# A change to a kernel

A Trainium2 kernel in raw Bass. Each change is traced through the code before it is run; then its result is given, and at the end why.

## The inputs

From the reference program:

~~~python
D_MODEL = 1024
BATCH = 1
SEQ = 256
DEPTH = 2
GRID_W = 64
N_BRANCH = 4
BRANCH_W = 256
HEAD_DIM = 64
ATT_HEADS = 4
ATT_KV_HEADS = 2
ATT_BLOCK = 128
ROPE_THETA = 10000.0
QK_EPS = 1e-6
RW_HEADS = 4
RW_DECAY_LORA = 64
RW_A_LORA = 64
RW_G_LORA = 128
RW_GN_EPS = 64e-5
RW_SIZES = (BRANCH_W, BRANCH_W, BRANCH_W, RW_DECAY_LORA, RW_DECAY_LORA, RW_A_LORA, RW_G_LORA)
RW_COLS = sum(RW_SIZES)
S5_GROUP = 16
S5_GROUPS = BRANCH_W // S5_GROUP
S5_STATE = 64
ML_HEADS = 4
ML_CHUNK = 64
ML_CONV_W = 5
IN_SIZES = (ATT_HEADS * HEAD_DIM, ATT_KV_HEADS * HEAD_DIM, ATT_KV_HEADS * HEAD_DIM, RW_COLS, BRANCH_W,
            2 * BRANCH_W, BRANCH_W, 2 * ML_HEADS, 2 * ML_HEADS, BRANCH_W)
IN_COLS = sum(IN_SIZES)
D_FF = 2816
N_EXPERTS = 8
TOP_K = 2
D_FF_EXPERT = 3584
N_DENSE = (DEPTH + 1) // 2
N_MOE = DEPTH // 2
ALPHA = (2 * DEPTH) ** 0.25
BETA = (8 * DEPTH) ** -0.25
LN_EPS = 1e-5
kernel_name = 'hybrid_gated_parallel_encoder'
~~~

The reference program's inputs, by name, type and shape:

~~~text
x: float32 [1, 256, 1024]
w_in: float32 [2, 1024, 2896]
b_in: float32 [2, 2896]
att_gq: float32 [2, 64]
att_gk: float32 [2, 64]
rw_mix: float32 [2, 2, 1088]
rw_w0: float32 [2, 2, 256]
rw_w2: float32 [2, 2, 64, 256]
rw_a0: float32 [2, 256]
rw_a2: float32 [2, 64, 256]
rw_g2: float32 [2, 128, 256]
rw_kk: float32 [2, 256]
rw_ka: float32 [2, 256]
rw_rk: float32 [2, 4, 64]
rw_ln_g: float32 [2, 256]
rw_ln_b: float32 [2, 256]
s5_lam_re: float32 [2, 2, 16, 64]
s5_lam_im: float32 [2, 2, 16, 64]
s5_log_dt: float32 [2, 2, 16]
s5_b_re: float32 [2, 16, 64, 16]
s5_b_im: float32 [2, 16, 64, 16]
s5_c_re: float32 [2, 2, 16, 16, 64]
s5_c_im: float32 [2, 2, 16, 16, 64]
s5_d: float32 [2, 256]
s5_glu_w: float32 [2, 256, 256]
s5_glu_b: float32 [2, 256]
ml_conv_w: float32 [2, 5, 512]
ml_conv_b: float32 [2, 512]
ml_ib: float32 [2, 2, 4]
ml_fb: float32 [2, 2, 4]
w_gate: float32 [2, 4, 1024, 1024]
b_gate: float32 [2, 4, 1024]
w_branch: float32 [2, 4, 256, 1024]
w_out: float32 [2, 1024, 1024]
ln1_g: float32 [2, 1024]
ln1_b: float32 [2, 1024]
ffn_w1: float32 [1, 1024, 2816]
ffn_w3: float32 [1, 1024, 2816]
ffn_w2: float32 [1, 2816, 1024]
moe_router: float32 [1, 1024, 8]
moe_w1: float32 [1, 8, 1024, 3584]
moe_w3: float32 [1, 8, 1024, 3584]
moe_w2: float32 [1, 8, 3584, 1024]
ln2_g: float32 [2, 1024]
ln2_b: float32 [2, 1024]
~~~

## The kernel

This version passes the check below. Parts that the changes do not touch are left out, as marked.

~~~python
from contextlib import ExitStack
import numpy as np
import concourse.bass as bass
from concourse import mybir
from concourse.alu_op_type import AluOpType as ALU
F32 = mybir.dt.float32
I32 = mybir.dt.int32
U32 = mybir.dt.uint32
ACT = mybir.ActivationFunctionType
AX = mybir.AxisListType.X
P = 128
T = 256
TT = T // P
D = 1024
KT = D // P
DEPTH = 2
W = 256
NBR = 4
HD = 64
# ... lines 20 to 22 left out
NE = 8
# ... lines 24 to 26 left out
CAP = 88
# ... lines 28 to 45 left out
STRIP = 64
# ... lines 47 to 124 left out
def encoder(nc, A):
    with ExitStack() as ctx:
        def sb(name, shape, dt=F32):
            return ctx.enter_context(nc.sbuf_tensor(name, shape, dt))
        def sem(name):
            return ctx.enter_context(nc.semaphore(name))
        banks = [ctx.enter_context(nc.psum_tensor(f"bank{i}", [P, 512], F32)) for i in range(8)]
        RB = 6
        ring = sb("ring", [P, RING, UNIT])
        x_tok = sb("x_tok", [P, TT, D])
        xT = sb("xT", [P, KT, T])
# ... lines 136 to 143 left out
        ln_cols = sb("ln_cols", [P, 2 * DEPTH, 2, KT])
# ... lines 145 to 158 left out
        def C(name, k=0, n=None):
            at, m = CO[name]
            return cst[:, at + k:at + (m if n is None else k + n)]
# ... lines 162 to 164 left out
        def M(name, k=0, n=None):
            at, m = PM[name]
            return pm[:, at + k:at + (m if n is None else k + n)]
        ident = C("ident")
        EPS6, EPSG, EPSL, HALFPI = (C("eps", k, 1) for k in range(4))
        S = {n: sem(n) for n in (
            "bank_filled", "act_freed", "dve_freed", "act_step", "dve_step", "x_lo_loaded", "x_hi_loaded", "w0_loaded", "early_loaded", "cst_loaded", "pv_loaded", "pm_loaded", "pv2_loaded", "pm2_loaded",
            "lnp_loaded", "ln_cols_loaded", "xT_ready", "xT_ready_dve", "p_ready", "pads_zeroed", "unit_used", "stored",
            "at_qg", "at_sq", "at_rs", "at_qr", "at_v", "at_max", "at_exp", "at_p", "at_pT", "at_done",
            "rw_params", "rw_scaled", "rw_shift", "rw_th", "rw_tg", "rw_sg", "rw_ta", "rw_tw", "rw_gate", "rw_kk",
            "rw_sq", "rw_ss", "rw_bonus", "rw_V", "rw_cum", "rw_exp", "rw_feat", "rw_tok", "rw_M", "rw_CT", "rw_P",
# ... lines 176 to 194 left out
            def step(ins, name=None, hold=True):
                name = name or own
                inc(ins, name)
                if hold:
                    eng.wait_ge(S[name], issued[name])
# ... lines 200 to 276 left out
        ml_vt = area(16160, TT, 4, HD + 1)
        ml_S = area(13088, 2, 2, T)
        ml_E, ml_W = area(14112, 2, 2, T), area(15136, 2, 2, T)
        ml_h, ml_so, ml_dn = area(17184, TT, W), area(3328, 2, T), area(17696, 8)
        mg_t, mg_t0 = area(18816, 512), area(3840, 512)
        merged = x_tok.rearrange("p a d -> p (a d)").rearrange("p (k t) -> p k t", k=KT)
# ... lines 283 to 299 left out
        ln_bs, ln_mv, ln_rstd = area(11264, TT, 2, 6), area(11288, TT, 2), area(11292, TT)
        ff_sl, ff_h = area(11300, 2, T), area(11812, 4, T)
        xg, xg_next = area(12836, KT, CAP), area(13604, KT, CAP)
        ys_part, x_cols = area(14372, 2 * P), area(14628, TT, 2 * P)
        ys = area(12836, D)
        sel, selw, selwT = area(15396, TT, CAP), area(18640, TT, P), area(15780, T)
        ro = area(16036, 40, 16)
        logitsT = area(16800, T)
        CAPP = 96
        yT = area(17100, 2, KT, CAPP)
        z_sum = xT.rearrange("p k t -> p (k t)").rearrange("p (a d) -> p a d", a=TT)
        nine = [area(16676 + 20 * k, TT, NE + 2) for k in range(3)]
        rank9, choice9, weight9 = (a[:, :, 0:NE + 1] for a in nine)
        def resid(doubled):
            return C("resid", P * doubled, P)
        def wait_xT(eng, call, tt, kt):
            if kt % 4 == 0 and not tt:
                eng.wait_ge(S["xT_ready"], 4 * (call - 1) + kt // 4 + 1)
            elif kt % 2 == 0 and tt:
                name, value = ("xT_ready", 4 * (call - 1) + 3) if kt < 4 else ("xT_ready_dve", 2 * (call - 1) + 1)
                eng.wait_ge(S[name], value + kt % 4 // 2)
        FILL_GATES = {0: (0, 3), 1: (1, 0), 2: (1, 1), 3: (1, 2), 4: (1, 3)}
        ROWS_LEVEL, TOKENS_LEVEL = 3, (1, 2)
        S5_BU_AT, S5_READ_AT, S5_ANGLE_AT = 1, {6: 0, 8: 1, 10: 2}, {1: 0, 3: 1, 5: 2, 7: 3}
        S5_TABLES_AT, S5_WEIGHTS_AT = (4, 7, 12), 16
        BRANCH_DONE = [("at_done", 4), ("rw_done", 1), ("s5_done", 1), ("ml_done", 1)]
        FINAL_BANK = (4, 5, 7, 3)
        BLOCKS = EX_STEPS // EX_RING
        HIDDEN_BANK, HIDDEN_LAST = (0, 1, 0, 1, 0, 1, 4), (3, 3, 2, 2, 2, 2, 7)
        ACTIVE_H = ff_h.rearrange("p a b -> p (a b)")[:, 0:EX_RING * CAP].rearrange("p (a b) -> p a b", a=EX_RING)
        ex_slot, ex_loaded = [], []
        for m in range(EX_RING):
            if m < len(extra):
                ex_slot.append(extra[m])
# ... lines 334 to 339 left out
        def _(pe):
            releases = {}
            def open_bank(name, release, count=None, bank=None):
                n = len(jobs)
                releases[release] = count or releases.get(release, 0) + 1
                if bank is None:
# ... lines 346 to 348 left out
                job_at[name] = n % RB if bank is None else bank
                unfilled.append(name)
                return banks[job_at[name]]
# ... lines 352 to 361 left out
            def transposed_x(call, ready, beside):
                for tt in range(TT):
                    for hf in range(2):
                        ready(tt, hf)
                        if tt and hf:
                            b = open_bank(("xT", call, tt, hf), "xT_ready_dve", 2 * call)
                        else:
                            b = open_bank(("xT", call, tt, hf), "xT_ready", 4 * (call - 1) + (4 if tt else hf + 1))
                        for k in range(4):
                            last = nc.tensor.transpose(b[:, k * P:(k + 1) * P],
                                                       x_tok[:, tt, (4 * hf + k) * P:(4 * hf + k + 1) * P], ident)
                        fill(last, ("xT", call, tt, hf))
                    if tt == 0:
                        beside(0, range(0, 4))
                beside(0, range(4, KT))
                beside(1, range(KT))
            def project_first(tt, kts):
                w = unit_wait(pe, ("in", 1, 0))
                if tt == 0 and kts[0] == 0:
                    open_bank(("in", 1, 0), "p_ready", bank=6)
                for kt in kts:
                    wait_xT(pe, 2, tt, kt)
                    for j in range(2):
                        last = mm(banks[6][:, j * T + tt * P:j * T + (tt + 1) * P], w[:, j, kt * P:(kt + 1) * P],
                                  xT[:, kt, tt * P:(tt + 1) * P], start=(tt == kt == j == 0), stop=(kt == KT - 1),
                                  skip_group_check=True)
# ... lines 388 to 390 left out
            def hidden_first(tt, kts):
                u0 = first_ff[0]
                for i in range(2):
                    if tt == 0 and kts[0] == 0:
                        pe.wait_ge(slot_loaded[i], 16 * slot_uses(u0 + i))
                    for g in range(2):
                        for kt in kts:
                            if i == g == 0:
                                wait_xT(pe, 1, tt, kt)
                            last = mm(banks[6 + i][:, g * T + tt * P:g * T + (tt + 1) * P],
                                      ring[:, i, (g * KT + kt) * P:(g * KT + kt + 1) * P],
                                      xT[:, kt, tt * P:(tt + 1) * P], start=(tt == kt == g == 0), stop=(kt == KT - 1),
                                      skip_group_check=True)
                    if tt:
                        last.then_inc(S["h_filled"], 1)
            def route_first(tt, kts):
                if tt == 0 and kts[0] == 0:
# ... lines 408 to 421 stand in the diff
                for k, (j0, n) in list(enumerate(IN_UNITS))[L:]:
                    if j:
                        w = unit_wait(pe, ("in", L, k))
                    else:
                        pe.wait_ge(S["w0_loaded"], 16)
                        w = stream[units["in", L, k]][2]
                    for i in range(n):
# ... lines 429 to 432 left out
                        for kt in range(KT):
                            if j == 0 and kt % 4 == 0:
                                pe.wait_ge(S[("x_lo_loaded", "x_hi_loaded")[kt // 4]], 16)
                            last = mm(b[:, (j % 2) * T:(j % 2 + 1) * T], w[:, i, kt * P:(kt + 1) * P], xT[:, kt, :],
                                      start=(kt == 0), stop=(kt == KT - 1))
# ... lines 438 to 449 left out
            def head_means(L):
                pe.wait_ge(S["at_sq"], L + 1)
                b = open_bank(("ms", L, 0), "act_freed")
                fill(mm(b[:, :], C("mean64"), at_sq[:, 0:2, :].rearrange("p a b -> p (a b)"), start=True, stop=True))
                b = open_bank(("ms", L, 1), "act_freed")
                fill(mm(b[:, 0:T], C("mean64"), at_sq[:, 2, :], start=True, stop=True))
            def rotations(L):
                pe.wait_ge(S["at_qg"], L + 1)
                b = open_bank(("rot", L, 0), "dve_freed")
                fill(mm(b[:, :], C("rot"), at_qg[:, 0:2, :].rearrange("p a b -> p (a b)"), start=True, stop=True))
                b = open_bank(("rot", L, 1), "dve_freed")
                fill(mm(b[:, 0:T], C("rot"), at_qg[:, 2, :], start=True, stop=True))
                b = open_bank(("v", L), "at_v")
                for tt in range(TT):
# ... lines 464 to 639 left out
            def s5_read(L, n):
                d, half = n // 2, n % 2
# ... lines 642 to 644 left out
                for k in range(4):
                    for i in range(4):
                        col = (0, 1, 2, 2)[k]
                        last = mm(banks[6 + half][32 * i:32 * i + 32, 0:T],
                                  s5_cc[:, col, (d * S5T + half * 4 + i) * 32:(d * S5T + half * 4 + i + 1) * 32],
                                  s5_pr[k][:, i, :], start=(d == 0 and k == 0), stop=(d == 1 and k == 3),
                                  skip_group_check=True)
# ... lines 652 to 745 left out
            def out_projection(L):
# ... lines 747 to 751 left out
                for u in range(4):
# ... lines 753 to 756 left out
                    for c, k in order:
                        kt = 2 * u + c
                        last = mm(b[k][:, :], merged[:, kt, (k // 2) * P:(k // 2 + 1) * P],
                                  w[:, c, (k % 2) * 512:(k % 2 + 1) * 512], start=False, stop=(kt == KT - 1),
                                  skip_group_check=True)
                        if kt == KT - 1:
# ... lines 763 to 769 left out
            def h_products(w, bank):
                for g in range(2):
                    for kt in range(KT):
                        last = mm(bank[:, g * T:(g + 1) * T], w[:, (g * KT + kt) * P:(g * KT + kt + 1) * P],
                                  xT[:, kt, :], start=(kt == 0), stop=(kt == KT - 1))
                last.then_inc(S["h_filled"], 1)
            def dense():
# ... lines 777 to 780 left out
                def hidden(s, i):
                    pe.wait_ge(slot_loaded[i], 16 * (u0 // RING + 1) + (s - i) * 4)
                    pe.wait_ge(S["h_ready"], s - 1)
                    h_products(ring[:, i, :], banks[6 + i % 2])
                def down(s, i, last_step=False):
                    pe.wait_ge(S["h_ready"], s + 1)
                    for k in range(4):
                        last = mm(banks[2 + k][:, :], ff_h[:, i, (k // 2) * P:(k // 2 + 1) * P],
                                  ring[:, i, 2 * D + (k % 2) * 512:2 * D + (k % 2 + 1) * 512],
                                  start=False, stop=last_step, skip_group_check=True)
# ... lines 791 to 794 left out
                for k in range(4):
                    residual(banks[2 + k], k // 2, k % 2, False)
                down(0, 0)
                with pe.Fori(0, FF_STEPS - 2, 4) as s:
                    for i in range(4):
                        hidden(s + i + 2, (i + 2) % 4)
                        down(s + i + 1, (i + 1) % 4)
                down(FF_STEPS - 1, (FF_STEPS - 1) % 4, True)
                issued["unit_used"] += FF_STEPS
# ... lines 804 to 811 stand in the diff
                mm(b[:, NE:2 * NE], C("ones"), ro[:, 0, 0:NE], start=True, stop=False)
# ... lines 813 to 818 stand in the diff
                pe.wait_ge(S["sel_ready"], 1)
                for g in range(2):
                    for k in range(4):
# ... lines 822 to 830 stand in the diff
                    return last
                def turn(bank, at, src):
                    for c in range(0, P, STRIP):
                        last = mm(bank[c:c + STRIP, at:at + P], src[:, c:c + STRIP], ident, start=True, stop=True)
                    return last
                def block(it, at, n):
                    loads = pe.snap(at * 16)
                    steps = pe.snap(at * EX_RING)
                    def hidden(s):
# ... lines 840 to 842 left out
                        strips(ex_slot[s], xg, banks[HIDDEN_BANK[s]], n)
                    def down(s):
                        pe.wait_ge(S["h_ready"], steps + (h0 + s + 1))
                        for dt in range(KT):
                            for c in range(0, P, STRIP):
                                o = 2 * D + dt * P + c
                                last = mm(banks[2 + dt // 4][c:c + STRIP, dt % 4 * CAP:dt % 4 * CAP + n],
                                          ex_slot[s][:, o:o + STRIP], ACTIVE_H[:, s, 0:n],
                                          start=(s == 0 and dt % 4 == 0), stop=(s == EX_RING - 1),
                                          skip_group_check=True)
# ... lines 853 to 856 left out
                    pe.wait_ge(S["y_part"], at + 1)
# ... lines 858 to 864 left out
                    pe.wait_ge(S["sel_ready"], it + 2)
                    pe.wait_ge(S["xs_staged"], at + 1)
                    for i in range(2):
                        last = gather(banks[7], i * CAP, lambda tt, c: x_cols[:, tt, i * P + c:i * P + c + STRIP])
# ... lines 869 to 871 left out
                    for tt in range(TT):
                        for c in range(0, P, STRIP):
                            last = mm(banks[5][c:c + STRIP, tt * 2 * P:(tt + 1) * 2 * P],
                                      selwT[0:CAP, tt * P + c:tt * P + c + STRIP], ys_part[0:CAP, :], start=True,
# ... lines 876 to 878 left out
                def turn_selw(n):
                    pe.wait_ge(S["sel_ready"], n)
                    for tt in range(TT):
                        last = turn(banks[6], tt * P, selw[:, tt, :])
# ... lines 883 to 887 left out
                            turn_selw(it + 1)
                            with pe.Fori(0, BLOCKS) as b:
                                block(it, pe.snap(it * BLOCKS + b), PLACES[first])
                turn_selw(passes * NE + 1)
# ... lines 892 to 904 stand in the diff
                                  ys[0:CAP, hf * 512:(hf + 1) * 512], start=False, stop=True, skip_group_check=True)
                    last.then_inc(S["sc_filled"], 1)
            def gather(bank, at, cols):
                for tt in range(TT):
                    for c in range(0, P, STRIP):
                        last = mm(bank[c:c + STRIP, at:at + CAP], cols(tt, c), sel[:, tt, :], start=(tt == 0),
                                  stop=(tt == 1), skip_group_check=True)
                return last
            def strips(w, rhs, bank, n):
                for g in range(2):
                    for kt in range(KT):
                        for c in range(0, P, STRIP):
                            at = (g * KT + kt) * P + c
                            last = mm(bank[c:c + STRIP, g * CAP:g * CAP + n], w[:, at:at + STRIP], rhs[:, kt, 0:n],
                                      start=(kt == 0), stop=(kt == KT - 1), skip_group_check=True)
                last.then_inc(S["h_filled"], 1)
            for L in range(DEPTH):
# ... lines 922 to 930 left out
                transposed_x(2 * L + 1, lambda tt, hf: pe.wait_ge(S["ln_z"], 4 * L + 2 * tt + hf + 1),
                             (hidden_first, route_first)[L])
                if L == 0:
                    dense()
                    assert len(jobs) % RB == 0
                    transposed_x(2, lambda tt, hf: pe.wait_ge(S["ln_z2"], 2 * tt + hf + 1), project_first)
                else:
                    router()
                    experts()
        def bank_of(eng, key):
            eng.wait_ge(S["bank_filled"], filled_at[key])
            return banks[job_at[key]]
        def two(b):
            return b[:, :].rearrange("p (a b) -> p a b", a=2)
        def flat(a):
            return a.rearrange("p a b -> p (a b)")
        @block.scalar
# ... lines 948 to 957 stand in the diff
                        if k == 3 or (tt and k == 1):
                            step(ins, "xT_ready", hold=False)
            def gate(L, br, k):
                b = bank_of(act, ("gate", L, br, k))
# ... lines 962 to 964 left out
                for q in range(2):
                    ins = f(gate_chunk(br, k)[:, q * T:(q + 1) * T], two(b)[:, q, :], ACT.Tanh, scale=0.5,
                            bias=small[:, 64 + 8 * br + 2 * k + q:65 + 8 * br + 2 * k + q])
                step(ins, "mg_gate", hold=False)
            def project(L):
                act.wait_ge(S["pads_zeroed"], L + 1)
                s5_phases(L, 0)
                for k in range((NTILE + 1) // 2):
                    b = bank_of(act, ("in", L, k))
                    for q in range(2):
                        j = 2 * k + q
                        if j < NTILE:
                            ins = f(proj[:, j, 2:2 + T], two(b)[:, q, :], ACT.Identity, bias=V("b_in", j))
# ... lines 978 to 989 left out
            def attention(L):
                act.wait_ge(S["at_qr"], L + 1)
                act.wait_ge(S["rw_params"], L + 1)
                for j in range(9):
                    ins = f(rw_sh[:, j, :], proj[:, R0 + j, 2:2 + T], ACT.Identity, scale=small[:, 32 + j:33 + j])
                step(ins, "rw_scaled")
                for n in range(4):
                    b = bank_of(act, ("score", L, n))
                    act.wait_ge(S["at_max"], 4 * L + n + 1)
                    for tt in range(TT):
                        ins = f(at_p[:, n, tt, :], two(b)[:, tt, :], ACT.Exp, bias=small[:, 4 * n + tt:4 * n + tt + 1],
                                scale=HD ** -0.5, accum_out=small[:, 4 * n + 2 + tt:4 * n + 3 + tt])
# ... lines 1002 to 1040 left out
            def rwkv(L):
# ... lines 1042 to 1051 left out
                for d in range(2):
                    b = bank_of(act, ("rww", L, d))
                    for q in range(2):
                        ins = f(rw_cex[:, 2 * d + q, :], two(b)[:, q, :], ACT.Tanh, scale=0.5,
                                bias=small[:, 50 + 2 * d + q:51 + 2 * d + q])
# ... lines 1057 to 1106 left out
            def s5_angles(L, n):
# ... lines 1108 to 1112 left out
                step(f(flat(s5_sin[n % 2]), flat(s5_fr), ACT.Sin, scale=6.2831850), "s5_sin")
            def s5_end(L):
# ... lines 1115 to 1117 left out
                step(f(flat(at_rs[:, 0:2, :]), b[:, :], ACT.Ln, bias=EPS6), "act_freed")
                b = bank_of(act, ("ms", L, 1))
                step(f(at_rs[:, 2, :], b[:, 0:T], ACT.Ln, bias=EPS6), "act_freed")
                step(f(flat(at_rs), flat(at_rs), ACT.Exp, scale=-0.5), "at_rs")
# ... lines 1122 to 1124 left out
                step(f(flat(s5_g), flat(s5_g), ACT.Tanh, scale=0.7978845608028654), "s5_th")
                gate(L, 2, 1)
                b = bank_of(act, ("glu", L))
                for k in range(2):
                    ins = f(s5_u[:, k, :], two(b)[:, k, :], ACT.Tanh, scale=0.25, bias=small[:, 56 + k:57 + k])
                step(ins, "s5_glu")
            def mlstm(L):
# ... lines 1132 to 1134 left out
                for tt in range(TT):
# ... lines 1136 to 1139 left out
                step(f(flat(rw_q), b[:, :], ACT.Ln, bias=EPSG), "act_freed")
                step(f(flat(rw_q), flat(rw_q), ACT.Exp, scale=-0.5), "rw_rs")
                def scaled(h):
# ... lines 1143 to 1145 left out
                    step(f(ml_S[:, h % 2, :, :], two(b), ACT.Copy, scale=1.0 / 32), "ml_S", hold=False)
# ... lines 1147 to 1157 left out
                    gate(L, 3, h + 1)
                    weights(h + 2)
                gate(L, 3, 3)
            def norm(k, scale):
# ... lines 1162 to 1173 stand in the diff
                    act.wait_ge(S["h_ready"], before + (s - 1))
                f(ff_sl[:, i % 2, 0:n], bank[:, 0:n], ACT.Silu).then_inc(S["h_silu"], 1)
            def dense():
                for s in range(2):
                    gate_hidden(s, s, T, banks[6 + s], first=True)
                for s in range(2, FF_STEPS):
                    gate_hidden(s, s, T, banks[6 + s % 2])
                    if s == S5_TABLES_AT[0]:
                        act.wait_ge(S["pv2_loaded"], 16)
                        s5_tables(1, 0)
# ... lines 1184 to 1189 stand in the diff
                        .then_inc(S["z_init"], 1)
                act.wait_ge(S["passes_ready"], 1)
                passes = act.value_load(n_pass[0:1, 0:1], min_val=1, max_val=4)
                h0 = FF_STEPS
                with act.Fori(0, passes) as ps:
                    for e in range(NE):
# ... lines 1196 to 1198 left out
                        for s in range(EX_STEPS):
                            b = s // EX_RING
                            if s % EX_RING == 0:
                                if b or e:
                                    act.wait_ge(S["xg_gathered"], at + b)
                                nc.scalar.copy(x_cols, x_tok[:, :, 2 * P * b:2 * P * (b + 1)])\
                                    .then_inc(S["xs_staged"], 1)
                            gate_hidden(h0 + s, s, PLACES[e], banks[HIDDEN_BANK[s % EX_RING]], before=steps)
                    act.wait_ge(S["xg_gathered"], ps * (NE * BLOCKS) + NE * BLOCKS)
                act.wait_ge(S["yT_turned"], 1)
                nc.scalar.copy(ys[0:CAP, 0:512], banks[0][0:CAP, :]).then_inc(S["ys_lo"], 1)
# ... lines 1210 to 1217 left out
            for L in range(DEPTH):
# ... lines 1219 to 1229 left out
                else:
                    act.wait_ge(S["ro_diff"], 1)
                    step(f(ro[:, 4, 0:2], ro[:, 4, 0:2], ACT.Exp), "ro_exp")
# ... lines 1233 to 1235 left out
        def _(dve):
            step = stepper(dve, "dve_step")
            tt_, ts, stt, cp = (nc.vector.tensor_tensor, nc.vector.tensor_scalar, nc.vector.scalar_tensor_tensor,
# ... lines 1239 to 1516 left out
            def s5(L):
                q = lambda k: s5_q[:, k, :]
                s5_fraction(L, 0)
                for n in range(4):
                    cos, sin = s5_cos[n % 2], s5_sin[n % 2]
                    d, half = n // 2, n % 2
# ... lines 1523 to 1620 left out
            def read_xT(call):
                b = bank_of(dve, ("xT", call, 1, 1))
                for k in range(4):
                    kt = 4 + k
                    ins = ts(xT[:, kt, P:2 * P], b[:, k * P:(k + 1) * P], ln_cols[:, call - 1, 0, kt:kt + 1],
                             ln_cols[:, call - 1, 1, kt:kt + 1], ALU.mult, ALU.add)
                    if k % 2:
                        step(ins, "xT_ready_dve", hold=False)
# ... lines 1629 to 1644 left out
            def norm(k, sums, scale, name=None):
                for tt in range(TT):
# ... lines 1647 to 1649 left out
                    if k == 3:
                        dve.wait_ge(S["lnp_loaded"], 16)
                        for hf in range(2):
                            o = slice(hf * 512, (hf + 1) * 512)
                            step(stt(x_tok[:, tt, o], sums(tt, hf), ln_mv[:, tt, 0:1], ln_gb[:, 0, o], ALU.subtract,
                                     ALU.mult), hold=hf == 1)
                    dve.wait_ge(S["ln_sd"], TT * k + tt + 1)
                    step(nc.vector.reciprocal(ln_rstd[:, tt:tt + 1], ln_rstd[:, tt:tt + 1]))
                    for hf in range(2):
                        o = slice(hf * 512, (hf + 1) * 512)
                        if k == 3:
                            step(stt(x_tok[:, tt, o], x_tok[:, tt, o], ln_rstd[:, tt:tt + 1], ln_gb[:, 1, o], ALU.mult,
                                     ALU.add), "ln_done", hold=False)
                        else:
                            step(ts(x_tok[:, tt, o], sums(tt, hf), ln_mv[:, tt, 0:1], ln_rstd[:, tt:tt + 1], ALU.subtract,
                                    ALU.mult), name, hold=False)
            def gate_hidden(s, i, n, bank, before=None):
# ... lines 1667 to 1669 left out
                tt_(ff_h[:, i, 0:n], ff_sl[:, i % 2, 0:n], bank[:, n:2 * n], ALU.mult).then_inc(S["h_ready"], 1)
            def dense():
                for s in range(4):
                    gate_hidden(s, s, T, banks[6 + s % 2])
                for s in range(4, FF_STEPS):
                    gate_hidden(s, s % 4, T, banks[6 + s % 2], used_before["dense"])
# ... lines 1676 to 1683 left out
            def router():
                R = lambda k: ro[:, k, :]
                w2_ = lambda a: a.rearrange("p (t e) -> p t e", t=2)
                b = bank_of(dve, ("logits",))
                step(cp(R(1), b[:, 0:16]), "dve_freed")
                for tt in range(TT):
# ... lines 1690 to 1692 left out
                step(cp(R(3), ro_idx[:, :, :].rearrange("p a b -> p (a b)")))
                m, ix = w2_(R(2)), w2_(R(3))
                e8 = bc(C("e8"), 1, 2)
                tt_(w2_(R(6)), e8, bc(ix[:, :, 0], 2, NE), ALU.is_equal)
                step(tt_(w2_(R(7)), e8, bc(ix[:, :, 1], 2, NE), ALU.is_equal))
                step(tt_(R(0), R(6), R(7), ALU.add), "ro_done")
                step(tt_(R(4)[:, 0:2], m[:, :, 1], m[:, :, 0], ALU.subtract), "ro_diff")
                cp(choice9[:, :, 0:1], w2_(R(0))[:, :, 0:1])
                dve.wait_ge(S["ro_exp"], 1)
# ... lines 1702 to 1710 stand in the diff
                tt_(w2_(R(8)), w2_(R(6)), bc(R(5)[:, 0:2], 2, NE), ALU.mult)
                step(tt_(w2_(R(9)), w2_(R(7)), bc(R(5)[:, 2:4], 2, NE), ALU.mult))
                step(tt_(R(8), R(8), R(9), ALU.add))
            grid = lambda k: flat(ro[:, k:k + 4, :]).rearrange("p (a e) -> p a e", a=NE)
            counts, key, place = ro[:, 11, 0:NE], ro[:, 28, 0:NE], ro[:, 28, NE:2 * NE]
            at_place, scratch = grid(12), grid(16)
            in_place = ro[:, 29, 0:NE]
            def order_experts():
                step(stt(key, counts, float(NE), C("tie"), ALU.mult, ALU.add))
                step(tt_(scratch, bc(key, 1, NE), bc(key, 2, NE), ALU.is_gt))
                step(nc.vector.tensor_reduce(place, scratch, AX, ALU.add))
                step(tt_(at_place, bc(C("turn"), 2, NE), bc(place, 1, NE), ALU.is_equal))
                step(tt_(scratch, at_place, bc(counts, 1, NE), ALU.mult))
                step(nc.vector.tensor_reduce(in_place, scratch, AX, ALU.add))
            def count_passes():
                over = flat(ro[:, 20:22, :])[:, 0:3 * NE]
                step(tt_(over.rearrange("p (k e) -> p k e", k=3), bc(in_place, 1, 3),
                         C("places").rearrange("p (k e) -> p k e", k=3), ALU.is_gt))
                step(nc.vector.tensor_reduce(ro[:, 30, 0:NE], over.rearrange("p (k e) -> p e k", k=3), AX, ALU.add))
                step(nc.vector.tensor_reduce(ro[:, 31, 0:1], ro[:, 30, 0:NE], AX, ALU.max))
                step(ts(n_pass[:, :], ro[:, 31, 0:1], 1.0, None, ALU.add), "passes_ready", hold=False)
            def order_columns():
                w2_ = lambda a: a.rearrange("p (t e) -> p t e", t=2)
                big = flat(ro[:, 20:28, :]).rearrange("p (t a e) -> p t a e", t=2, a=NE)
                step(tt_(scratch, at_place, bc(C("e8"), 1, NE), ALU.mult))
                step(nc.vector.tensor_reduce(ro[:, 32, 0:NE], scratch, AX, ALU.add))
                step(cp(ex_id[:, :], ro[:, 32, 0:NE]), "ids_ready", hold=False)
                for dst, src in ((rank9, ro[:, 10, :]), (choice9, ro[:, 0, :]), (weight9, ro[:, 8, :])):
                    step(tt_(big, bc(at_place, 1, 2), bc(w2_(src), 2, NE), ALU.mult))
                    step(nc.vector.tensor_reduce(dst[:, :, 0:NE], big, AX, ALU.add))
                later = flat(ro[:, 20:23, :]).rearrange("p (t e k) -> p t e k", t=2, e=NE)
                step(tt_(later, bc(rank9[:, :, 0:NE], 3, 3),
                         bc(C("places").rearrange("p (k e) -> p e k", k=3), 1, 2), ALU.is_ge))
                step(nc.vector.tensor_reduce(w2_(ro[:, 33, :]), later, AX, ALU.add))
                step(tt_(w2_(ro[:, 33, :]), w2_(ro[:, 33, :]), bc(C("skip"), 1, 2), ALU.mult))
                step(tt_(rank9[:, :, 0:NE], rank9[:, :, 0:NE], w2_(ro[:, 33, :]), ALU.add))
                for dst in (choice9, weight9):
                    cp(dst[:, :, NE:NE + 1], dst[:, :, 0:1])
                step(ts(rank9[:, :, NE:NE + 1], rank9[:, :, 0:1], PASS, None, ALU.subtract))
            def experts():
                h0 = FF_STEPS
                def choose(e):
                    for tt in range(TT):
# ... lines 1754 to 1764 stand in the diff
                              ALU.add)
                def expert(it, e):
                    steps = dve.snap(it * EX_STEPS)
                    at = dve.snap(it * BLOCKS)
                    y = yT[:, e % 2, :, :]
                    for s in range(EX_STEPS):
                        b, i = s // EX_RING, s % EX_RING
                        bank = banks[HIDDEN_BANK[i]]
                        dve.wait_ge(S["h_silu"], steps + (h0 + s + 1))
                        if s == 1:
                            dve.wait_ge(S["selw_turned"], it + 1)
                            cp(selwT[0:CAP, :], banks[6][0:CAP, 0:T]).then_inc(S["wT_ready"], 1)
                        if s == 2:
                            choose(e + 1)
                        dve.wait_ge(S["unit_used"], steps + (used_before["experts"] + s - EX_RING + 1))
                        tt_(ACTIVE_H[:, i, 0:PLACES[e]], ff_sl[:, s % 2, 0:PLACES[e]],
                            bank[:, CAP:CAP + PLACES[e]], ALU.mult)\
                            .then_inc(S["h_ready"], 1)
                        if i < 4:
                            if s == 0:
                                dve.wait_ge(S["y_part"], at + 1)
                            for j in range(CAPP // 32):
                                ins = nc.vector.transpose(
                                    ys_part[32 * j:32 * j + 32, :].rearrange("p (n d) -> p n d", n=2)[:, :, 32 * i:32 * i + 32],
                                    yT[32 * i:32 * i + 32, 1 - e % 2, 2 * b:2 * b + 2, 32 * j:32 * j + 32])
# ... lines 1790 to 1794 left out
                        for k in range(2):
                            normed(xg_next, 2 * b + k, banks[7][:, k * CAP:(k + 1) * CAP]).then_inc(S["xg_ready"], 1)
                        if b == BLOCKS - 1:
                            dve.wait_ge(S["xg_ready"], KT * it + 2 * KT)
                            cp(flat(xg), flat(xg_next)).then_inc(S["xg_moved"], 1)
# ... lines 1800 to 1802 left out
                        tt_(z, banks[5][:, :].rearrange("p (a d) -> p a d", a=TT), z, ALU.add).then_inc(S["z_added"], 1)
                        dve.wait_ge(S["unit_used"], steps + (used_before["experts"] + s + 1))
                        if b:
                            dve.wait_ge(S["y_part"], at + b + 1)
                        for hf in range(2):
                            src = banks[2 + hf][:, 0:4 * CAP].rearrange("p (a c) -> p a c", a=4)[:, :, 0:PLACES[e]]
# ... lines 1809 to 1823 stand in the diff
                nc.vector.memset(ro[:, 39, 0:1], 0.0).then_inc(S["xg_moved"], 1)
# ... lines 1825 to 1830 stand in the diff
                    for e in range(NE):
                        expert(dve.snap(ps * NE + e), e)
                    ts(rank9, rank9, PASS, None, ALU.subtract).then_inc(S["rank_moved"], 1)
                    dve.wait_ge(S["rank_moved"], ps + 1)
                dve.wait_ge(S["selw_turned"], passes * NE + 1)
                cp(selwT[0:CAP, :], banks[6][0:CAP, 0:T]).then_inc(S["wT_ready"], 1)
                dve.wait_ge(S["yT_turned"], 2)
                cp(ys[0:CAP, 512:D], banks[1][0:CAP, :]).then_inc(S["ys_hi"], 1)
# ... lines 1839 to 1845 left out
            for L in range(DEPTH):
# ... lines 1847 to 1851 left out
                norm(2 * L, lambda tt, hf: bank_of(dve, ("out", L, 2 * tt + hf))[:, :], 0.5, "ln_z")
                if L == 0:
                    dve.wait_ge(S["ln_cols_loaded"], 16)
                read_xT(2 * L + 1)
                if L == 0:
# ... lines 1857 to 1859 left out
                    read_xT(2)
                else:
                    router()
# ... lines 1863 to 1865 left out
        def _(sp):
# ... lines 1867 to 1873 left out
            sp.dma_start(xT[:, 0:4, :], A["xT"][:, 0:4, :]).then_inc(S["x_lo_loaded"], 16)
            sp.dma_start(first[:, 0, :], A["w_in"][0, 0]).then_inc(S["w0_loaded"], 16)
            sp.dma_start(xT[:, 4:KT, :], A["xT"][:, 4:KT, :]).then_inc(S["x_hi_loaded"], 16)
# ... lines 1877 to 1921 left out
            for n in range(2 * TT):
                tt, o = n // 2, slice((n % 2) * 512, (n % 2 + 1) * 512)
                sp.wait_ge(S["ln_done"], n + 1)
                sp.dma_start(A["out"][tt * P:(tt + 1) * P, o], x_tok[:, tt, o]).then_inc(S["stored"], 16)
            sp.wait_ge(S["stored"], 16 * 2 * TT)
        @block.gpsimd
        def _(pool):
            nc.gpsimd.memset(proj[:, :, 0:2], 0.0)
            nc.gpsimd.memset(proj[:, :, 2 + T:PITCH], 0.0).then_inc(S["pads_zeroed"], 1)
            pool.dma_start(ln_cols[:, :, :, :], A["ln_cols"]).then_inc(S["ln_cols_loaded"], 16)
# ... lines 1932 to 1961 left out
    flat = cols.reshape(-1)
# ... lines 1963 to 2055 left out
~~~

## The check

Each version is built for the chip and then run in the instruction-level simulator with its race detector on. The run must end, and the outputs must be finite and agree with the reference within bounds. A version can fail by a data race, a semaphore race, a deadlock, NaN or inf, wrong values, a read of memory that it has not written, or a refusal by the build. The simulator fills memory that was never written with NaN and refuses most reads of bytes that still belong to an earlier tile.

## Change 1, to the kernel above

~~~diff
--- before.py
+++ after.py
@@ -408,14 +408,19 @@
                     open_bank(("logits",), "dve_freed", bank=6)
                 for kt in kts:
                     wait_xT(pe, 3, tt, kt)
-                    last = mm(banks[6][:, tt * NE:(tt + 1) * NE], xT[:, kt, tt * P:(tt + 1) * P], M("router", kt * NE, NE),
-                              start=(tt == kt == 0), stop=(kt == KT - 1), skip_group_check=True)
+                    for c in range(0, P, STRIP):
+                        o = tt * P + c
+                        last = mm(banks[6][c:c + STRIP, tt * NE:(tt + 1) * NE], xT[:, kt, o:o + STRIP],
+                                  M("router", kt * NE, NE), start=(tt == kt == 0), stop=(kt == KT - 1),
+                                  skip_group_check=True)
                 if tt:
                     fill(last, ("logits",))
             def residual(bank, tt, hf, doubled):
                 for q in range(4):
-                    last = mm(bank[:, q * P:(q + 1) * P], xT[:, 4 * hf + q, tt * P:(tt + 1) * P], resid(doubled),
-                              start=(q == 0), stop=False, skip_group_check=True)
+                    for c in range(0, P, STRIP):
+                        o = tt * P + c
+                        last = mm(bank[c:c + STRIP, q * P:(q + 1) * P], xT[:, 4 * hf + q, o:o + STRIP], resid(doubled),
+                                  start=(q == 0), stop=False, skip_group_check=True)
                 return last
             def project(L):
                 j = 2 * L
@@ -804,8 +809,7 @@
             def router():
                 assert len(jobs) % RB == 0
                 all_banks_free()
-                for k in range(4):
-                    residual(banks[2 + k], k // 2, k % 2, False).then_inc(S["z_filled"], 1)
+                z_start(range(0, 2))
                 pe.wait_ge(S["ro_done"], 1)
                 b = open_bank(("rank",), "dve_freed", bank=7)
                 mm(b[:, 0:NE], C("before"), ro[:, 0, 0:NE], start=True, stop=True)
@@ -813,6 +817,10 @@
                 mm(b[:, NE:2 * NE], C("before"), ro[:, 0, NE:2 * NE], start=False, stop=True)
                 mm(b[:, 2 * NE:3 * NE], C("ones"), ro[:, 0, 0:NE], start=True, stop=False)
                 fill(mm(b[:, 2 * NE:3 * NE], C("ones"), ro[:, 0, NE:2 * NE], start=False, stop=True), ("rank",))
+                z_start(range(2, 3))
+            def z_start(parts):
+                for k in parts:
+                    residual(banks[2 + k], k // 2, k % 2, False).then_inc(S["z_filled"], 1)
             def experts():
                 h0 = FF_STEPS
                 used_before["experts"] = issued["unit_used"]
@@ -822,9 +830,9 @@
                         kt = 4 * g + k
                         last = gather(banks[g], k * CAP, lambda tt, c: x_tok[:, tt, kt * P + c:kt * P + c + STRIP])
                     last.then_inc(S["xg_filled"], 1)
+                z_start(range(3, 4))
                 pe.wait_ge(S["passes_ready"], 1)
                 passes = pe.value_load(n_pass[0:1, 0:1], min_val=1, max_val=4)
-                pe.wait_ge(S["z_init"], 4)
                 def turn_y(bank, at, src, dts):
                     for n, dt in enumerate(dts):
                         last = nc.tensor.transpose(bank[0:CAP, at + n * P:at + (n + 1) * P], src[:, dt, 0:CAP], ident)
@@ -892,13 +900,16 @@
                 pe.wait_ge(S["z_added"], passes * (NE * BLOCKS) + 1)
                 total = lambda k: mm(banks[FINAL_BANK[k]][:, :], ident, z_sum[:, k // 2, (k % 2) * 512:(k % 2 + 1) * 512],
                                      start=True, stop=False, skip_group_check=True)
+                total(0)
                 pe.wait_ge(S["y_part"], passes * (NE * BLOCKS) + 1)
                 turn_y(banks[0], 0, yT[:, 1, :, :], range(0, 4)).then_inc(S["yT_turned"], 1)
                 turn_y(banks[1], 0, yT[:, 1, :, :], range(4, 8)).then_inc(S["yT_turned"], 1)
-                for k in range(4):
-                    total(k)
+                total(1)
                 pe.wait_ge(S["wT_ready"], passes * NE + 1)
                 for tt in range(TT):
+                    if tt:
+                        total(2)
+                        total(3)
                     for hf in range(2):
                         pe.wait_ge(S[("ys_lo", "ys_hi")[hf]], 1)
                         last = mm(banks[FINAL_BANK[2 * tt + hf]][:, :], selwT[0:CAP, tt * P:(tt + 1) * P],
@@ -948,10 +959,10 @@
         def _(act):
             step = stepper(act, "act_step")
             f = nc.scalar.activation
-            def read_xT(call, half):
-                for tt, hf in (((0, 0), (0, 1)), ((1, 0),))[half]:
+            def read_xT(call, parts):
+                for tt, hf, ks in parts:
                     b = bank_of(act, ("xT", call, tt, hf))
-                    for k in range(4):
+                    for k in ks:
                         kt = 4 * hf + k
                         ins = f(xT[:, kt, tt * P:(tt + 1) * P], b[:, k * P:(k + 1) * P], ACT.Identity,
                                 scale=ln_cols[:, call - 1, 0, kt:kt + 1], bias=ln_cols[:, call - 1, 1, kt:kt + 1])
@@ -1162,12 +1173,12 @@
                 f(small[:, 60:61], C("ones", 0, 1), ACT.Sqrt)
                 for tt in range(TT):
                     if tt and k < 3:
-                        read_xT(k + 1, 0)
+                        read_xT(k + 1, ((0, 0, (0, 1)),))
                     act.wait_ge(S["ln_sum"], TT * k + tt + 1)
                     step(f(ln_rstd[:, tt:tt + 1], ln_mv[:, tt, 1:2], ACT.Sqrt,
                            bias=C("eps", 5, 1) if scale == 0.5 else EPSL), "ln_sd", hold=False)
                 if k < 3:
-                    read_xT(k + 1, 1)
+                    read_xT(k + 1, ((0, 0, (2, 3)), (0, 1, range(4)), (1, 0, range(4))))
             def gate_hidden(s, i, n, bank, first=False, before=0):
                 act.wait_ge(S["h_filled"], before + (s + 1))
                 if not first:
@@ -1184,6 +1195,10 @@
                     if s == S5_TABLES_AT[1]:
                         s5_tables(1, 1)
             def experts():
+                act.wait_ge(S["xg_filled"], 2)
+                for k in range(2, 4):
+                    f(xg[:, 4 + k, :], banks[1][:, k * CAP:(k + 1) * CAP], ACT.Identity,
+                      scale=ln_cols[:, 2, 0, 4 + k:5 + k], bias=ln_cols[:, 2, 1, 4 + k:5 + k]).then_inc(S["xg_ready"], 1)
                 act.wait_ge(S["z_filled"], 4)
                 for k in range(4):
                     nc.scalar.copy(z_sum[:, k // 2, (k % 2) * 512:(k % 2 + 1) * 512], banks[2 + k][:, :])\
@@ -1702,9 +1717,15 @@
                 step(ts(R(5)[:, 0:2], R(4)[:, 0:2], 1.0, None, ALU.add))
                 step(nc.vector.reciprocal(R(5)[:, 0:2], R(5)[:, 0:2]))
                 step(tt_(R(5)[:, 2:4], R(4)[:, 0:2], R(5)[:, 0:2], ALU.mult))
+                nc.vector.memset(selw[:, :, :], 0.0)
                 b = bank_of(dve, ("rank",))
-                cp(rank9[:, :, 0:1], w2_(b[:, 0:16])[:, :, 0:1])
+                step(cp(rank9[:, :, 0:1], w2_(b[:, 0:16])[:, :, 0:1]))
+                choose_first()
                 step(cp(flat(ro[:, 10:12, :])[:, 0:24], b[:, 0:24]), "dve_freed")
+            def choose_first():
+                for tt in range(TT):
+                    ins = ts(sel[:, tt, :], C("cap"), rank9[:, tt, 0:1], choice9[:, tt, 0:1], ALU.is_equal, ALU.mult)
+                ins.then_inc(S["sel_ready"], 1)
             def route_weights():
                 R = lambda k: ro[:, k, :]
                 w2_ = lambda a: a.rearrange("p (t e) -> p t e", t=2)
@@ -1754,11 +1775,8 @@
                         if e < NE + 1:
                             ts(sel[:, tt, :], C("cap"), rank9[:, tt, e:e + 1], choice9[:, tt, e:e + 1], ALU.is_equal,
                                ALU.mult)
-                        if e:
-                            ins = ts(selw[:, tt, 0:CAP], C("cap"), rank9[:, tt, e - 1:e], weight9[:, tt, e - 1:e],
-                                     ALU.is_equal, ALU.mult)
-                        else:
-                            ins = nc.vector.memset(selw[:, tt, :], 0.0)
+                        ins = ts(selw[:, tt, 0:CAP], C("cap"), rank9[:, tt, e - 1:e], weight9[:, tt, e - 1:e],
+                                 ALU.is_equal, ALU.mult)
                     ins.then_inc(S["sel_ready"], 1)
                 def normed(dst, kt, src):
                     return ts(dst[:, kt, :], src, ln_cols[:, 2, 0, kt:kt + 1], ln_cols[:, 2, 1, kt:kt + 1], ALU.mult,
@@ -1809,15 +1827,13 @@
                             dst = y[:, 4 * hf:4 * hf + 4, 0:PLACES[e]]
                             ins = tt_(dst, src, dst, ALU.add) if b else cp(dst, src)
                         ins.then_inc(S["y_part"], 1)
-                choose(0)
                 order_experts()
                 count_passes()
-                dve.wait_ge(S["sel_ready"], 1)
                 nc.vector.memset(yT[:, 0, :, CAP:CAPP], 0.0)
-                nc.vector.memset(flat(yT[:, 1, :, :]), 0.0).then_inc(S["y_part"], 1)
+                nc.vector.memset(flat(yT[:, 1, :, :]), 0.0)
                 for g in range(2):
                     dve.wait_ge(S["xg_filled"], g + 1)
-                    for k in range(4):
+                    for k in range(4 - 2 * g):
                         ins = normed(xg, 4 * g + k, banks[g][:, k * CAP:(k + 1) * CAP])
                         ins.then_inc(S["xg_ready"], 1)
                 dve.wait_ge(S["xg_ready"], KT)
@@ -1825,6 +1841,7 @@
                 route_weights()
                 order_columns()
                 dve.wait_ge(S["z_init"], 4)
+                nc.vector.memset(ro[:, 37, 0:1], 0.0).then_inc(S["y_part"], 1)
                 nc.vector.memset(ro[:, 38, 0:1], 0.0).then_inc(S["z_added"], 1)
                 passes = dve.value_load(n_pass[0:1, 0:1], min_val=1, max_val=4)
                 with dve.Fori(0, passes) as ps:
~~~

### Trace

1. The hunks in order.
 - `route_first` and `residual`: output split into 64-row strips.
 - `router`: residuals go through `z_start(0..1)` before the rank matmuls (bank 7), then `z_start(2)`.
 - PE `experts`: `z_start(3)` follows the gathers (banks 0, 1); `wait z_init 4` is removed.
 - PE tail: the `total(k)` calls are spread out, banks 4, 5, 7, 3.
 - ACT `read_xT` takes parts; `norm` reads two chunks early and the rest late.
 - ACT `experts`: two reads of `banks[1]` into `xg`, with increments of `xg_ready`.
 - DVE `router`: memset of `selw`, a held rank9 copy, `choose_first`.
 - DVE `choose` loses its e=0 arm.
 - DVE `experts`: `choose(0)` and its wait go; bank 1 gets two reads instead of four; the first `y_part` increment moves behind `z_init`.

2. Strips. For q=0, c=0 writes partitions 0..63 and c=64 writes 64..127, both with `start=(q == 0)`. The Trainium skill's PSUM page says a first matmul clears bits over the bank times the quadrants written, so each strip clears only its own two quadrants. q=1..3 find clear bits and overwrite. In `route_first`, tt=0, kt=0 starts both strips; tt=1 writes columns 8..15 with clear bits, overwriting at kt=0 and adding after. Source columns `o:o + STRIP` match the output rows. Closed.

3. `z_filled`: k=0,1, then 2, then 3 gives four increments, and ACT waits for 4. `z_sum` aliases `xT`, so could ACT overwrite `xT` under a residual? All four residuals have finished at z_filled 4. The banks are 2, 3, 4, 5, apart from rank bank 7 and gather banks 0, 1. Closed.

4. First selection. DVE does `memset(selw)`, then `step(cp(rank9...))` held, then `choose_first`, which raises `sel_ready` to 1. `choice9[:, :, 0:1]` was copied before several held steps, so it has landed. `sel` is at 15396..15571; `selw` at 18640..18895 does not meet `yT`, 17100..18635. PE waits sel_ready 1, gathers, and `turn_selw(1)` later reads the zeros set before that increment. The remaining call shown is `choose(e + 1)`, with argument at least 1, so the missing e=0 arm is not needed there. `rank9` column 0 is replaced only later by `order_columns`. Closed.

5. `read_xT`: the early part is (0,0) with k=0,1, which makes no increment. Later (0,0) k=3 gives +1, (0,1) k=3 gives +1, (1,0) k=1 and k=3 give +2. The total is 4 per call in the order that `wait_xT` expects. Can PE's later position deadlock? PE needs xT_ready 1 before its tt=1 transposes; ACT needs `ln_sum` for tt=1, which DVE forms from sums, not from those transposes. DVE's tt=0 half needs ln_sd 1, which ACT issues before the early read. No cycle.

6. Removed `pe.wait_ge(S["z_init"], 4)`. Banks 2 and 3 are written by `down`, bank 4 by `hidden(6)`, bank 5 by the scatter. DVE now has `dve.wait_ge(S["z_init"], 4)` before `memset(ro[:, 37, 0:1]).then_inc(y_part)`, so PE's `wait y_part at+1` = 1 covers z_init. `down(0)` needs `h_ready`, which DVE raises in `expert`, after that same wait. The lines placing the early `hidden` calls are left out; steps 0 and 1 use banks 0 and 1, not 2..5. The printed lines show no exposed bank. The yT memsets lie before held steps and before the moved increment. Closed.

7. PE tail. `total(0)` writes bank 4 before the y_part wait. The last reader of bank 4 was the multiply of ring step 6, whose `h_ready` PE waited for in `down(6)`. z_sum is complete by the z_added wait. `total(1)` goes to bank 5, whose reader raised z_added. `total(2)` and `total(3)` come after y_part and before the tt=1 products, which use `start=False`. Bank 7's last shown readers are the `normed` reads, earlier in DVE's queue than the last y_part. Each total precedes its own product. Closed.

8. `xg_ready`. DVE raises 4 for g=0 and `4 - 2 * g` = 2 for g=1; ACT raises 2. DVE waits for `KT` = 8, which needs all eight, so no subset can meet it. Later it waits KT*it+16, again a full total. ACT writes xg chunks 6, 7 and DVE 0..5, disjoint. The `xg_moved` increment follows the full wait, so it carries ACT's writes too. No semaphore fault in the shown waits; where PE consumes it is left out.

9. Bank 1 itself. PE finishes the g=1 gathers and xg_filled becomes 2. ACT:
`act.wait_ge(S["xg_filled"], 2)`, then `f(xg[:, 4 + k, :], banks[1][:, k * CAP:(k + 1) * CAP] ...)` for k=2, 3: columns 176..351, all 128 partitions.
DVE:
`dve.wait_ge(S["xg_filled"], g + 1)` with g=1, then `normed(xg, 4 * g + k, banks[g][...])` for k=0, 1: columns 0..175 of the same bank, all partitions.
Does anything order the two pairs? ACT's increments go to xg_ready, and DVE waits on xg_ready only after its own reads. ACT waits on nothing DVE does after those reads begin. So both engines may start at the same level, xg_filled = 2.

10. Do disjoint columns and two reads make this harmless? The bytes are disjoint and neither side writes PSUM, so an ordinary byte race is absent. The Trainium skill's PSUM page counts otherwise: ScalarE and VectorE on the same bank and quadrant at once raise a collision, reads against reads included, also at disjoint columns, and colliding reads return mostly wrong data. All four quadrants of bank 1 are shared here.

11. Can timing alone keep them apart? DVE has the `order_experts` and `count_passes` chains, the yT memsets and four bank 0 reads before bank 1; PE meanwhile runs sixteen gather matmuls per g. If DVE is through its chain when xg_filled reaches 2, both begin together. If it is late, ACT's two reads may be over. No wait decides between these. Other bank sharing shown is ordered: `gate_hidden` on DVE waits `h_silu`, and score reads on ACT wait `at_max`. Bank 1 is the exception.

12. Weighing. The strips, residual order, selection, y_part move, tail and semaphore counts hold on the printed lines. The fault met first is the unordered ACT and DVE access to bank 1 at the start of `experts`. It depends on the check treating two reads as a bank conflict. The forecast is a data race of the PSUM bank kind; if reads against reads are not reported, the version would pass.

Verdict before the run: it fails with a data race (chance of passing: 45 in 100).

### Result

The version failed with a data race.

~~~text
PsumBankConflict: PSUM bank conflict (core 0): Activation READ(bank1) and the earlier DVE READ(bank1) both use PSUM bank 1, partitions 0-31, and nothing orders them: the earlier instruction is DVE instruction #959 and engine Activation is only synchronized with DVE instructions through #940.
Prior Instruction I-10063 : DVE TensorScalarPtr out=[dt.float32@arena_set+13276:[[19328, 128], [1, 88]]] in=[dt.float32@bank1_set+88:[[512, 128], [1, 88]], dt.float32@ln_cols_set+37:[[64, 128], [1, 1]], dt.float32@ln_cols_set+45:[[64, 128], [1, 1]]] op0=AluOpType.mult reverse0=False op1=AluOpType.add reverse1=False apply_transpose=False is_tensor_scalar_addr=False is_scalar_tensor_tensor=False is_tensor_tensor_scan=False negate_second_output=False  update:S[xg_ready]++1
Current Instruction I-6796 : ACT Activation wait:S[xg_filled]>=2 out=[dt.float32@arena_set+13364:[[19328, 128], [1, 88]]] in=[dt.float32@bank1_set+176:[[512, 128], [1, 88]], dt.float32@ln_cols_set+46:[[64, 128], [1, 1]], dt.float32@ln_cols_set+38:[[64, 128], [1, 1]], 0] func=ActivationFunctionType.Identity  update:S[xg_ready]++1
~~~

## Trying a fix

Step 9 found it: DVE's read at bank1 column 88, I-10063, and ACT's at 176, I-6796, each follow only `xg_filled`. A repair must order them or give each bank one reader; all bank 1 reads to ACT keeps both engines reading.

~~~diff
--- before.py
+++ after.py
@@ -1197,5 +1197,5 @@
             def experts():
                 act.wait_ge(S["xg_filled"], 2)
-                for k in range(2, 4):
+                for k in range(4):
                     f(xg[:, 4 + k, :], banks[1][:, k * CAP:(k + 1) * CAP], ACT.Identity,
                       scale=ln_cols[:, 2, 0, 4 + k:5 + k], bias=ln_cols[:, 2, 1, 4 + k:5 + k]).then_inc(S["xg_ready"], 1)
@@ -1832,9 +1832,7 @@
                 nc.vector.memset(yT[:, 0, :, CAP:CAPP], 0.0)
                 nc.vector.memset(flat(yT[:, 1, :, :]), 0.0)
-                for g in range(2):
-                    dve.wait_ge(S["xg_filled"], g + 1)
-                    for k in range(4 - 2 * g):
-                        ins = normed(xg, 4 * g + k, banks[g][:, k * CAP:(k + 1) * CAP])
-                        ins.then_inc(S["xg_ready"], 1)
+                dve.wait_ge(S["xg_filled"], 1)
+                for k in range(4):
+                    normed(xg, k, banks[0][:, k * CAP:(k + 1) * CAP]).then_inc(S["xg_ready"], 1)
                 dve.wait_ge(S["xg_ready"], KT)
                 nc.vector.memset(ro[:, 39, 0:1], 0.0).then_inc(S["xg_moved"], 1)
~~~

DVE now reads only bank 0 and ACT only bank 1, so that pair shares no bank. The count stays 4 + 4 = 8, and DVE's wait for `KT` carries ACT's reads and PE's second gather group into everything after it. The xg chunks 0..3 and 4..7 are disjoint. The risk is a left-out wait on a partial `xg_ready` count, or a second fault in the reordered PE tail; the trace found neither in the printed lines. Chance of passing: 85 in 100.

The patched version passed the check.

The pass confirms that one reader per bank, with the total still 8, satisfies the check; it was not run on a chip. The patch cures the fault: bank 1 is no longer shared at that point. It changes the change's 6-to-2 split of reads to 4 and 4, so ACT makes four before its `z_init` copies. The split could have stayed with `act.wait_ge(S["xg_ready"], 6)` before ACT's two reads, at the cost of their overlap; that form was not run. An order or one reader per bank is also not all that the rule allows: two engines may read one bank at once in different quadrants.

## Why change 1 failed

The rule that decides is per bank and 32-partition quadrant, reads against reads included. The PSUM page states it, and the message applies it to two reads of disjoint columns. Before the change DVE alone made all four reads of bank 1, so no two engines read it there.

On a chip, the PSUM page says overlapping reads raise a collision and mostly return wrong data. Whether these two overlap in time there is not run.

The trace in hindsight. Steps 9 and 10 decided it, and both hold: the same level of `xg_filled`, the same bank and all four quadrants.

The result settles the doubt in step 12 about whether two reads are reported: they are. It also bears out step 9's claim that no wait orders ACT behind DVE's reads.

Step 6 rested partly on left-out lines for the placing of the early `hidden` calls, and step 8 on the left-out PE wait for `xg_moved`. The patched version passed with both unchanged in the code, so the check found no second fault there.

To carry over. When evacuation of one PSUM bank is split between ScalarE and VectorE, look for a wait between the two readers by bank and quadrant; disjoint columns and read-only access do not help. Where both engines are to read at once, give each its own bank or its own quadrants of the bank, and check that the total of the shared completion count still matches its wait.
